# A change to a kernel

A Trainium2 kernel in raw Bass. Each change is traced through the code before it is run; then its result is given, and at the end why.

## The inputs

From the reference program:

~~~python
D_MODEL = 1024
BATCH = 1
SEQ = 512
DEPTH = 1
GRID_W = 64
CTX_LEN = 256
GLA_HEADS = 4
GLA_DK = 64
GLA_DV = 128
GLA_WIDTH = GLA_HEADS * GLA_DV
GATE_RANK = 16
GATE_NORMALIZER = 16.0
CHUNK = 64
POOL_WINDOWS = (2, 4, 8, 16)
POOL_GROUP = 128
POOL_WIDTH = POOL_GROUP * len(POOL_WINDOWS)
MIX_WIDTH = GLA_WIDTH + POOL_WIDTH
Q_COLS = GLA_HEADS * GLA_DK
K_COLS = GLA_HEADS * GLA_DK
V_COLS = GLA_WIDTH
G_COLS = GLA_WIDTH
A_COLS = 2 * GATE_RANK
P_COLS = POOL_WIDTH
OFF_K = Q_COLS
OFF_V = OFF_K + K_COLS
OFF_G = OFF_V + V_COLS
OFF_A = OFF_G + G_COLS
OFF_P = OFF_A + A_COLS
IN_COLS = OFF_P + P_COLS
N_GROUPS = 4
EXPERTS_PER_GROUP = 8
N_EXPERTS = N_GROUPS * EXPERTS_PER_GROUP
TOP_K_INNER = 2
D_EXPERT = 256
EPS = 1e-6
DEPTH_2 = 2
N_A_LAYERS = DEPTH_2 // 2
N_B_LAYERS = DEPTH_2 - N_A_LAYERS
GDN_HEADS = 8
GDN_DK = 128
GDN_DV = 128
GDN_KDIM = GDN_HEADS * GDN_DK
GDN_VDIM = GDN_HEADS * GDN_DV
QKV_DIM = 2 * GDN_KDIM + GDN_VDIM
CONV_WIDTH = 4
SB_HEADS = 8
def setup_inputs(seed=0):
    out = dict(first_inputs(seed))
    for name, value in second_inputs(seed + 1).items():
        if name != "x":
            out[name + "_2"] = value
    return out
def setup_inputs(seed=0):
    import zlib
    import numpy as np
    out = dict(_drawn_inputs(seed))
    spreads = {}
    factors = {'attn_norm_2': 5.377,
     'ffn_norm_2': 5.193,
     'gdn_o_gain_2': 8.0,
     'kv_norm_2': 23.134,
     'k_gain_2': 22.888,
     'sb_q_gain_2': 26.708}
    for name, (base, spread) in spreads.items():
        noise = np.random.default_rng([zlib.crc32(name.encode()), seed]).standard_normal(out[name].shape)
        drawn = base * np.exp(spread * noise) if base else spread * noise
        out[name] = __import__('jax').numpy.asarray(drawn.astype(out[name].dtype))
    for name, factor in factors.items():
        out[name] = (out[name] * factor).astype(out[name].dtype)
    return out
~~~

## The kernel

This version passes the check below. Parts that the changes do not touch are left out, as marked.

~~~python
from contextlib import ExitStack
import numpy as np
import concourse.bass as bass
from concourse import mybir
F32 = mybir.dt.float32
U8 = mybir.dt.uint8
F32R = mybir.dt.float32r
ALU = mybir.AluOpType
ACT = mybir.ActivationFunctionType
AX = mybir.AxisListType
P = 128
D = 1024
# ... lines 13 to 18 left out
SLOTS = 8
NEXP = 32
FF = 2816
FT = FF // P
# ... lines 23 to 37 left out
        self.at, n = {}, 0
# ... lines 39 to 88 left out
    blocks, at = [], {}
# ... lines 90 to 103 left out
def program(nc, xT, ctxT, stream, experts, small, params, heads8, wdec, table, windows, outT):
    with ExitStack() as ctx:
# ... lines 106 to 144 left out
        def load_blocks(sp, upto_block):
            upto_block = min(upto_block, STREAM.n)
            def one(b, i=None):
                s = b % SLOTS
                back = b - SLOTS + 1
                if i is None:
# ... lines 151 to 160 left out
            turns = (upto_block - issued[0]) // SLOTS
            if turns > 1:
                with sp.Fori(0, turns) as i:
                    for j in range(SLOTS):
                        one(issued[0] + j, i)
                issued[0] += turns * SLOTS
# ... lines 167 to 169 left out
        def block_here(pe, b, later=None):
            v = 16 * (b // SLOTS + 1)
            pe.wait_ge(block_in[b % SLOTS], v if later is None else later * 16 + v)
# ... lines 173 to 199 left out
        def norm(name, src, dst, gain, shift=None, n=T, also=None, loads=None):
            with ExitStack() as st:
# ... lines 202 to 204 left out
                with nc.Block() as block:
# ... lines 206 to 208 left out
                    def _(act):
# ... lines 210 to 213 left out
                        if shift is not None:
# ... lines 215 to 288 left out
        wd_zero, wd_in, wa_rounded, wa_split, w_rounded, w_split = (
# ... lines 290 to 296 left out
        with nc.Block() as block:
# ... lines 298 to 306 left out
            def _(pool):
# ... lines 308 to 311 left out
                for n, b in enumerate(ORDER):
# ... lines 313 to 318 left out
                    for h in range(2):
                        c = slice(h * 512, (h + 1) * 512)
                        pool.tensor_copy(w_hi[:, n % 2, c], ring[:, s, c]).then_inc(w_rounded, 1)
                        pool.wait_ge(w_rounded, 2 * n + h + 1)
                        pool.tensor_tensor(ring_lo[:, s, c], ring[:, s, c], w_hi[:, n % 2, c].bitcast(F32), ALU.subtract
                                           ).then_inc(w_split, 1)
            @block.tensor
            def _(pe):
# ... lines 327 to 333 left out
                def split_here(n, half=0):
                    pe.wait_ge(w_split, 2 * n + half + 1)
# ... lines 336 to 555 left out
            def _(ve):
# ... lines 557 to 591 left out
                def rest(lo, hi, src, k, c, rounded, done):
                    ve.wait_ge(rounded, k + 1)
# ... lines 594 to 923 left out
        def fast_project_out(name, act_in, first_block, gate, next_block, meanwhile=None, places=None):
            with ExitStack() as st:
                if places is None:
# ... lines 927 to 930 left out
                a_rounded, a_split, w_rounded, used, added = (
                    sem(f"{name}_{n}") for n in ("a_rounded", "a_split", "w_rounded", "used", "added"))
                with nc.Block() as block:
# ... lines 934 to 950 left out
                    def _(act):
                        def round_block(n):
# ... lines 953 to 956 left out
                            act.activation(w_hi[:, n % 2, :], ring[:, b % SLOTS, :], ACT.Copy).then_inc(w_rounded, 1)
# ... lines 958 to 963 left out
                    def _(ve):
                        def rest_of_block(n):
                            ve.wait_ge(w_rounded, n + 1)
# ... lines 967 to 974 left out
                        for n in range(KT):
# ... lines 976 to 978 left out
                            if gate is None:
# ... lines 980 to 983 left out
        def project_out(name, act_in, first_block, gate, next_block):
            added = sem(name + "_added")
            with nc.Block() as block:
# ... lines 987 to 994 left out
                def _(ve):
                    for n in range(KT):
                        ve.wait_ge(blocks_done, first_block + n + 1)
                        if gate is None:
# ... lines 999 to 1047 left out
        (o_a_rounded, o_a_split, o_w_rounded, o_used, o_added) = (
            sem(f"o_{n}") for n in ("a_rounded", "a_split", "w_rounded", "used", "added"))
# ... lines 1050 to 1085 left out
        with nc.Block() as block:
# ... lines 1087 to 1089 left out
            def _(sp):
# ... lines 1091 to 1147 left out
                with sp.Fori(2, later) as i:
# ... lines 1149 to 1167 left out
            def _(pe):
# ... lines 1169 to 1311 left out
                with pe.Fori(2, quads(pe)) as i:
                    two_pairs(i, later_heavy, later_down)
            @block.scalar
            def _(act):
# ... lines 1316 to 1358 left out
                with act.Fori(0, quads(act)) as i:
# ... lines 1360 to 1373 left out
            def _(pool):
# ... lines 1375 to 1410 left out
                turns = quads(pool)
# ... lines 1412 to 1416 left out
                with pool.Fori(0, turns) as i:
# ... lines 1418 to 1434 left out
            def _(ve):
# ... lines 1436 to 1593 left out
                with ve.Fori(0, quads(ve)) as i:
# ... lines 1595 to 1644 left out
        relay, h_rounded, h_split, w_rounded, w_split = (
# ... lines 1646 to 1657 left out
        with nc.Block() as block:
# ... lines 1659 to 1661 left out
            def turns(eng, one_turn, last):
                one_turn(0, None, False)
                with eng.Fori(0, HEADS // 2 - 2) as i:
# ... lines 1665 to 1672 left out
            def _(pe):
# ... lines 1674 to 1740 left out
                def one_turn(t, before, final):
                    def tile(u, j):
                        if before is not None:
# ... lines 1744 to 1748 left out
                        if before is None and n == 7:
                            pe.wait_ge(ab_cols, 1)
                        pe.wait_ge(w_split, t * 8 + n + 1)
# ... lines 1752 to 1756 left out
                    for u in range(2):
                        tile(u, 0)
                        tile(u, 1)
                        if before is not None:
                            sums(u, before)
                    if before is None:
# ... lines 1763 to 1766 left out
                turns(pe, one_turn, lambda before: [sums(u, before) for u in range(2)])
            @block.gpsimd
            def _(pool):
                def rest_of_block(t, n):
                    pool.wait_ge(w_rounded, t * 8 + n + 1)
                    s = (BG + n) % SLOTS
                    pool.tensor_tensor(ring_lo[:, s, :], ring[:, s, :], g_w[:, n % 4, :].bitcast(F32), ALU.subtract
                                       ).then_inc(w_split, 1)
# ... lines 1775 to 1783 left out
                with pool.Fori(0, HEADS // 2 - 1) as i:
# ... lines 1785 to 1787 left out
            def _(act):
                def round_block(t, n):
                    s = (BG + n) % SLOTS
                    act.wait_ge(block_in[s], t * 16 + 16 * ((BG + n) // SLOTS + 1))
                    act.activation(g_w[:, n % 4, :], ring[:, s, :], ACT.Copy).then_inc(w_rounded, 1)
# ... lines 1793 to 1842 left out
                def one_turn(t, before, final):
# ... lines 1844 to 1854 left out
                    for u in range(2):
                        block_used(2 * u)
                        block_used(2 * u + 1)
                        if before is not None:
                            roots(u, before)
                        for j in range(2):
                            silu(u, j)
                            act.wait_ge(silued[u], t * 3 + j + 1)
                            if before is not None:
# ... lines 1864 to 1872 left out
                turns(act, one_turn, lambda before: None)
            @block.vector
            def _(ve):
# ... lines 1876 to 1936 left out
                def one_turn(t, before, final):
# ... lines 1938 to 1950 left out
                    for u in range(2):
                        convolve(u, 0)
                        convolve(u, 1)
                        if before is not None:
                            normalise(u, before)
                    if before is None:
# ... lines 1957 to 1967 left out
                turns(ve, one_turn, last_means)
# ... lines 1969 to 1985 left out
        S = {n: [sem(f"i_{n}{u}") for u in range(2)] for n in names}
# ... lines 1987 to 1996 left out
        with nc.Block() as block:
# ... lines 1998 to 2102 left out
            def _(act):
# ... lines 2104 to 2115 left out
                def keep_kv(p, u):
                    h = 2 * p + u
                    act.wait_ge(S["kv_tr"][u], p + 1)
                    for a, bank, keep in ((1, 4 * u + 1, V), (2, 4 * u, K)):
                        if keep is K:
# ... lines 2121 to 2266 left out
                            read_products(p + 1, 0)
                            first_level(p + 1, 0)
                            read_products(p + 1, 1)
                        for u in range(2):
                            update(p, lv, u)
                        if more and lv == 2:
                            decays(p + 1, 0)
                        if more and lv == 3:
                            decays(p + 1, 1)
                        if more and lv == 4:
                            first_level(p + 1, 1)
                        if more and lv == 5:
                            keep_kd(p + 1, 0)
                        if more and lv == 6:
                            keep_kd(p + 1, 1)
        st.close()
        retire()
        st = gdn.enter_context(ExitStack())
        St = sb("St", [P, HEADS, P], on=st)
        vn = sb("vn", [P, HEADS, P], on=st)
        nrm = sb("on_rows", [P, P], on=st)
        eps = sb("on_eps", [P, 1], on=st)
        sqb, tz = (hctx[:, :, :].rearrange("p a b -> p (a b)")[:, n * D:(n + 1) * D].rearrange("p (h t) -> p h t", t=P)
                   for n in range(2))
        w_hi, w_lo = over("t_whi", [P, 2, 1024], F32R, "KD"), over("t_wlo", [P, 2, 1024], F32R, "KD", 8192)
        a_hi, a_lo = over("gdnout_ahi", [P, KT, T], F32R, "K"), over("gdnout_alo", [P, KT, T], F32R, "Q")
        BGO = STREAM["gdnout"].start
        hot = TABLES["hot"].start + 7
        s_zero, ws_done, vn_done, so_done, sd_done, o_squared, o_kept2 = (
            [sem(f"{n}{g}") for g in range(2)]
            for n in ("s_zero", "ws_done", "vn_done", "so_done", "sd_done", "o_squared", "o_kept2"))
        s_next = [sem(f"s_next{g}") for g in range(2)]
        eps_set, n_sum, n_root, n_inv, a_done, w_rounded, used, added = (
            sem(f"on_{n}") for n in ("eps_set", "sum", "root", "inv", "a_done", "w_rounded", "used", "added"))
        n_back, z_scaled, x_ready, x_rounded, x_split = (
            [sem(f"on_{n}{g}") for g in range(2)] for n in ("back", "z_scaled", "x_ready", "x_rounded", "x_split"))
        def hs(g):
            return slice(4 * g, 4 * g + 4)
        def chunk(n):
            return slice(n * P, (n + 1) * P)
        def four_heads(x):
            return x.rearrange("p (h e) -> p h e", h=4)
        t_places = (over("t_hhi", [P, KT, T], F32R, "St"), over("t_hlo", [P, KT, T], F32R, "Z"),
                    over("t_act", [P, FT, T], F32, "mix"), over("t_sq", [P, KT, T], F32, "hn"),
                    over("t_rs", [P, T], F32, "St", 16384), over("t_ahi", [P, 2, T], F32R, "St", 18432),
                    over("t_alo", [P, 2, T], F32R, "St", 22528))
        PLACES = (4, 5, 6, 7, 0, 1, 2, 3)
        class Part:
            def __init__(self, **made):
                self.tensor, self.scalar, self.vector, self.gpsimd = (
                    made[n] for n in ("tensor", "scalar", "vector", "gpsimd"))
                self.scalar_beside, self.vector_beside = made.get("scalar_beside"), made.get("vector_beside")
                self.signals = made["signals"]
        HT = T // 2
        x_first = (over("s_xhi", [P, 4, 4, HT], F32R, "St"), over("s_xlo", [P, 4, 4, HT], F32R, "Z"))
        x_more = over("s_xmore", [P, 4, 4, HT], F32R, "tab",
                      -(-(home["tab"] + 4 * TABLES["level"].start - 128) // 256) * 256 + 128 - home["tab"])
        x_last = over("s_xlast", [P, 2, 4, HT], F32R, "St", 18432)
        s_w = (over("s_wfirst", [P, 4, 2, 512], F32R, "hn"), over("s_wlast", [P, 3, 2, 512], F32R, "KD"))
        x_raw = (over("s_xraw", [P, 4, 4, HT], F32, "Z"), over("s_xlraw", [P, 2, 4, HT], F32, "St", 18432),
                 over("s_xmraw", [P, 4, 4, HT], F32, "tab",
                      -(-(home["tab"] + 4 * TABLES["level"].start - 128) // 256) * 256 + 128 - home["tab"]))
        s_raw = (over("s_wfraw", [P, 4, 2, 512], F32, "hn"), over("s_wlraw", [P, 3, 2, 512], F32, "KD"))
        d_w = over("d_w", [P, 2, 2, 1024], F32R, "hn")
        s_v = over("s_v", [P, 3, HT], F32, "mix", 4 * FT * T)
        def feed_forward(layer, came_used, came):
            act_, rs, a_hi, a_lo = (t_places[n] for n in (2, 4, 5, 6))
            sg = hctx[:, :, :].rearrange("p (a b) t -> p a (b t)", b=2)
            B0 = STREAM[f"gu{layer}"].start
            B1 = STREAM[f"down{layer}"].start
            names = ("x_ready", "x_formed", "x_rounded", "x_split", "squared", "added_up", "summed", "root",
                     "formed", "w_rounded", "w_split", "product", "moved", "kept", "u_made",
                     "g_scaled", "silu", "u_scaled", "act_ready", "a_rounded", "a_split", "row_done", "last_row",
                     "added")
            (x_ready, x_formed, x_rounded, x_split, squared, added_up, summed, root,
             formed, w_rounded, w_split, product, moved, kept, u_made,
             g_scaled, silu_done, u_scaled, act_ready, a_rounded, a_split, row_done, last_row,
             added) = (sem(f"ff_{n}{layer}") for n in names)
            TURN = 4
            turns = (FT - 2) // TURN
# ... lines 2347 to 2353 stand in the diff
            def at(count, i, each):
                return count if i is None else i * (TURN * each) + count
            def w_of(o, rest):
                return s_w[0][:, o, rest, :] if o < 4 else s_w[1][:, o - 4, rest, :]
            def x_hi(o):
                return x_first[0][:, o, :, :] if o < 4 else x_more[:, o - 4, :, :]
            def x_lo(o):
                return x_first[1][:, o, :, :] if o < 4 else x_last[:, o - 4, :, :] if o < 6 else x_more[:, 3, :, :]
            def x_of(o):
                return x_raw[0][:, o, :, :] if o < 4 else x_raw[1][:, o - 4, :, :] if o < 6 else x_raw[2][:, 3, :, :]
            def raw_w(o):
                return s_raw[0][:, o, 1, :] if o < 4 else s_raw[1][:, o - 4, 1, :]
            def out_of(p, o):
                return ps[:, 4 - 4 * (p % 2) + BANKS[o], 0:HT]
            def block(n, which, i):
                b = B0 + 2 * n + which
                return b % SLOTS, at(16 * (b // SLOTS + 1), i, 4)
            def weights(n, which, half):
                return ring[:, (B0 + 2 * n + which) % SLOTS, half * 512:(half + 1) * 512]
# ... lines 2373 to 2387 stand in the diff
                        pe.wait_ge(w_split, 5)
                    if o == 5:
                        pe.wait_ge(w_split, at(6 * p + 6, i, 6))
                        pe.wait_ge(u_made, at(2 * p + 1, i, 2))
                    if o == 6:
                        pe.wait_ge(blocks_done, at(B0 + 2 * p + 2, i, 2))
                    for k in range(4):
                        c = slice(k * P, (k + 1) * P)
                        for last, w, x in ((0, 0, x_hi(o)), (0, 1, x_hi(o)), (1, 0, x_lo(o))):
                            m = pe.matmul(out_of(p, o), w_of(o, w)[:, c], x[:, k, :], start=k == 0 and o in (0, 2) and w < 1
                                          and not last, stop=k == 3 and last == 1, skip_group_check=o not in (0, 2))
                    m.then_inc(product, 1)
                def one_pair(p, i=None):
                    for o in range(1, 6):
                        times(p, o, i)
                    times(p + 1, 0, i)
                    times(p, 6, i)
                for o in range(6):
                    pe.wait_ge(x_split, X_SPLIT[o])
                    times(0, o)
                    if o == 4:
                        pe.wait_ge(added_up, KT - 1)
                        pe.matmul(ps[:, 3, :], ones, sg[:, 0, :], start=True, stop=True).then_inc(summed, 1)
# ... lines 2411 to 2417 stand in the diff
                    times(FT - 1, o)
                for f in range(FT):
                    pe.wait_ge(blocks_done, B1 + f + 1)
                    pe.wait_ge(a_split, f + 1)
                    for n in PLACES:
                        if f == 0:
                            pe.wait_ge(act_ready, FT - 1 if n >= 4 else FT)
                        c = slice(n * P, (n + 1) * P)
                        m = three(pe, ps[:, n, :], d_w[:, f % 2, 0, c], d_w[:, f % 2, 1, c],
                                  a_hi[:, f % 2, :], a_lo[:, f % 2, :], f == 0, f == FT - 1)
                        if f == FT - 1:
                            m.then_inc(last_row, 1)
                    if f < FT - 1:
                        m.then_inc(row_done, 1)
            def round_down(act, f):
                b = B1 + f
                act.wait_ge(block_in[b % SLOTS], 16 * (b // SLOTS + 1))
                if f < 2:
                    act.wait_ge(product, done(FT - 1, 1 if f == 0 else 3))
                else:
                    act.wait_ge(row_done, f - 1)
                act.activation(d_w[:, f % 2, 0, :], ring[:, b % SLOTS, :], ACT.Copy).then_inc(w_rounded, 1)
            def rest_of_down(ve, f):
                ve.wait_ge(w_rounded, 7 * FT + f + 1)
                ve.tensor_tensor(d_w[:, f % 2, 1, :], ring[:, (B1 + f) % SLOTS, :], d_w[:, f % 2, 0, :].bitcast(F32),
                                 ALU.subtract).then_inc(blocks_done, 1)
            def round_row(act, f):
                if f >= 2:
                    act.wait_ge(row_done, f - 1)
                else:
                    act.wait_ge(product, done(FT - 1, S4))
                act.wait_ge(u_scaled, f + 1)
                act.activation(a_hi[:, f % 2, :], act_[:, f, :], ACT.Copy).then_inc(a_rounded, 1)
            def scale_row(ve, f):
                ve.wait_ge(act_ready, f + 1)
                ve.tensor_tensor(act_[:, f, :], act_[:, f, :], rs[:, :], ALU.mult).then_inc(u_scaled, 1)
            def rest_of_row(ve, f):
                ve.wait_ge(a_rounded, f + 1)
                ve.tensor_tensor(a_lo[:, f % 2, :], act_[:, f, :], a_hi[:, f % 2, :].bitcast(F32),
                                 ALU.subtract).then_inc(a_split, 1)
            def raw_of(k):
                return x_raw[0][:, 0:3:2, k, :] if k < 4 else x_raw[1][:, 0:2, k - 4, :]
            def scale_tile(act, k):
                act.wait_ge(came, k + 1)
                gain = col("ffn", 8 * layer + k)
                act.activation(raw_of(k), res[:, k, :].rearrange("p (h t) -> p h t", h=2), ACT.Copy, scale=gain
                               ).then_inc(x_ready, 1)
                if k < 4:
                    act.activation(x_hi(0)[:, k, :], res[:, k, 0:HT], ACT.Copy, scale=gain).then_inc(x_rounded, 1)
            def square_tile(act, k):
                if k >= 4:
                    act.wait_ge(added_up, k - 3)
                act.activation(sg[:, k and 1 + (k - 1) % 3, :], res[:, k, :], ACT.Square).then_inc(squared, 1)
            def round_x(act, o, formed_, part=slice(0, 4)):
                act.wait_ge(x_formed, formed_)
                act.activation(x_hi(o)[:, part, :], x_of(o)[:, part, :], ACT.Copy).then_inc(x_rounded, 1)
            def scalar_beside(act, n):
                scale_tile(act, n)
                square_tile(act, n)
                if n == 2:
                    for o in (A11, S3, S1, S2):
                        round_w(act, 0, o)
                if n == 4:
                    round_x(act, T1, 1)
                if n == 5:
                    round_x(act, T2, 2, slice(0, 2))
                    round_x(act, T3, 4, slice(0, 2))
            def round_w(act, n, o, i=None):
# ... lines 2486 to 2492 stand in the diff
                act.activation(w_of(o, 0), raw_w(o) if src is None else src, ACT.Copy).then_inc(w_rounded, 1)
            def start_second(act, p, i=None):
                act.wait_ge(product, at(done(p, 0), i, 7))
                act.activation(out_of(p, 1), out_of(p, 0), ACT.Copy).then_inc(moved, 1)
            def start_third(act, p, i=None):
                act.wait_ge(product, at(done(p, 1), i, 7))
                act.activation(out_of(p, 3), out_of(p, 1), ACT.Copy).then_inc(moved, 1)
            def keep(act, p, o, i=None):
                to = s_v[:, p % 2, :] if o == 1 else s_v[:, 2, :]
                act.wait_ge(product, at(done(p, o), i, 7))
                act.activation(to, out_of(p, o), ACT.Copy).then_inc(kept, 1)
            def gate(act, p, i=None):
                act.wait_ge(g_scaled, at(2 * p + 2, i, 2))
                act.activation(sg[:, p % 4, :], sg[:, p % 4, :], ACT.Silu).then_inc(silu_done, 1)
            def scalar(act):
                def one_pair(p, i=None):
                    start_third(act, p, i)
                    keep(act, p, 1, i)
                    round_w(act, p + 1, A11, i)
                    keep(act, p, 2, i)
                    if p == 1 and i is None:
                        gate(act, 0)
                    for o in (S3, S1, S2, A12):
                        round_w(act, p + 1, o, i)
                    start_second(act, p + 1, i)
                    gate(act, p, i)
                    round_w(act, p + 1, S4, i)
                    round_w(act, p + 1, A22, i)
                scale_tile(act, KT - 2)
                round_x(act, T2, 5, slice(2, 3))
                round_x(act, T3, 6, slice(2, 3))
                scale_tile(act, KT - 1)
                start_second(act, 0)
                round_x(act, T2, 8, slice(3, 4))
                round_x(act, T3, 9, slice(3, 4))
                square_tile(act, KT - 2)
                act.wait_ge(came_used, KT)
                round_w(act, 0, A12)
                round_x(act, B21, 10)
                square_tile(act, KT - 1)
                start_third(act, 0)
                keep(act, 0, 1)
                round_w(act, 0, S4)
                keep(act, 0, 2)
                round_x(act, B22, 10)
                round_w(act, 1, A11)
                round_w(act, 0, A22)
                round_x(act, T4, 10)
                act.wait_ge(root, 1)
# ... lines 2542 to 2550 stand in the diff
                    one_pair(1 + q)
                with act.Fori(1, turns) as i:
                    for q in range(TURN):
                        one_pair(1 + q, i)
                start_third(act, FT - 1)
                keep(act, FT - 1, 1)
                keep(act, FT - 1, 2)
                for f in range(2):
                    round_down(act, f)
                gate(act, FT - 1)
                for f in range(2):
                    round_row(act, f)
                for f in range(1, FT):
                    if f >= 2:
                        round_row(act, f)
                    if f + 1 < FT and f + 1 >= 2:
                        round_down(act, f + 1)
            def gpsimd(pool):
                pool.wait_ge(squared, 1)
                for k in range(1, KT):
                    pool.wait_ge(squared, k + 1)
                    if k > 1:
                        pool.wait_ge(added_up, k - 1)
                    pool.tensor_tensor(sg[:, 0, :], sg[:, 0, :], sg[:, 1 + (k - 1) % 3, :], ALU.add
                                       ).then_inc(added_up, 1)
            def form_x(ve, out, one, two, part):
                ve.tensor_tensor(x_of(out)[:, part, :], x_of(one)[:, part, :], x_of(two)[:, part, :], ALU.subtract).then_inc(x_formed, 1)
            def rest_of_x(ve, o, rounded, part=slice(0, 4)):
                ve.wait_ge(x_rounded, rounded)
                ve.tensor_tensor(x_lo(o)[:, part, :], x_of(o)[:, part, :],
                                 x_hi(o)[:, part, :].bitcast(F32), ALU.subtract).then_inc(x_split, 1)
# ... lines 2582 to 2603 stand in the diff
                    m.then_inc(blocks_done, 2)
                else:
                    m.then_inc(w_split, 1)
            def vector_beside(ve, n):
                if n == 2:
                    s, v = block(0, 0, None)
                    ve.wait_ge(block_in[s], v)
                    for o in (S3, S1, S2):
                        form(ve, 0, o)
                    for o in (A11, S3, S1, S2):
                        rest_of_w(ve, 0, o)
                if n == 4:
                    ve.wait_ge(x_ready, 4)
                    form_x(ve, T1, T3, B11, slice(0, 4))
                    rest_of_x(ve, B11, 4)
                if n == 5:
                    part = slice(0, 2)
                    ve.wait_ge(x_ready, 6)
                    ve.wait_ge(x_formed, 1)
                    form_x(ve, T2, B22, T1, part)
                    ve.wait_ge(x_formed, 2)
                    form_x(ve, T4, B21, T2, part)
                    form_x(ve, T3, B22, T3, part)
                    rest_of_x(ve, T2, 6, part)
                    rest_of_x(ve, T3, 7, part)
                if n == 6:
                    part = slice(2, 3)
                    ve.wait_ge(x_ready, 7)
                    form_x(ve, T2, B22, T1, part)
                    form_x(ve, T3, B22, T3, part)
                    ve.wait_ge(x_formed, 5)
                    form_x(ve, T4, B21, T2, part)
            def vector(ve, beside=None):
                def row_of(p, i, a, b):
                    return act_[:, p, a:b] if i is None else flat(act_[:, bass.ds(i * TURN + p, 1), a:b])
                def up_late(p, i=None):
                    ve.wait_ge(product, at(done(p, 3), i, 7))
                    ve.wait_ge(kept, at(2 * p + 2, i, 2))
                    ve.tensor_tensor(row_of(p, i, HT, T), s_v[:, 2, :], out_of(p, 3), ALU.add).then_inc(u_made, 1)
                def gate_early(p, i=None):
                    ve.wait_ge(product, at(done(p, 4), i, 7))
                    ve.tensor_tensor(sg[:, p % 4, 0:HT], out_of(p, 0), rs[:, 0:HT], ALU.mult).then_inc(g_scaled, 1)
                def gate_late(p, i=None):
                    ve.wait_ge(product, at(done(p, 5), i, 7))
                    ve.tensor_tensor(sg[:, p % 4, HT:T], out_of(p, 5), rs[:, HT:T], ALU.mult).then_inc(g_scaled, 1)
                def up_early(p, i=None):
                    ve.wait_ge(product, at(done(p, 6), i, 7))
                    ve.tensor_tensor(row_of(p, i, 0, HT), s_v[:, p % 2, :], out_of(p, 6), ALU.add).then_inc(u_made, 1)
                def gated(p, i=None):
                    ve.wait_ge(u_made, at(2 * p + 2, i, 2))
                    ve.wait_ge(silu_done, at(p + 1, i, 1))
                    ve.tensor_tensor(row_of(p, i, 0, T), row_of(p, i, 0, T), sg[:, p % 4, :], ALU.mult
                                     ).then_inc(act_ready, 1)
                def one_pair(p, i=None):
                    rest_of_w(ve, p + 1, A11, i)
                    form(ve, p + 1, S3, i)
                    up_late(p, i)
                    form(ve, p + 1, S1, i)
                    form(ve, p + 1, S2, i)
                    rest_of_w(ve, p + 1, S3, i)
                    rest_of_w(ve, p + 1, S1, i)
                    if p == 1 and i is None:
                        gated(0)
                    gate_early(p, i)
                    rest_of_w(ve, p + 1, A12, i)
                    gate_late(p, i)
                    form(ve, p + 1, S4, i)
                    rest_of_w(ve, p + 1, S2, i)
                    rest_of_w(ve, p + 1, S4, i)
                    up_early(p, i)
                    rest_of_w(ve, p + 1, A22, i)
                    gated(p, i)
                third, last = slice(2, 3), slice(3, 4)
                rest_of_x(ve, T2, 8, third)
                rest_of_x(ve, T3, 9, third)
                ve.wait_ge(x_ready, KT)
                form_x(ve, T2, B22, T1, last)
                form_x(ve, T3, B22, T3, last)
                ve.wait_ge(x_formed, 8)
                form_x(ve, T4, B21, T2, last)
                rest_of_x(ve, T2, 10, last)
                rest_of_x(ve, T3, 11, last)
                rest_of_x(ve, T1, 5)
                ve.wait_ge(w_split, 4)
                ve.tensor_tensor(raw_w(S4), weights(0, 0, 1), w_of(S2, 0).bitcast(F32), ALU.subtract
                                 ).then_inc(x_formed, 1)
                ve.wait_ge(x_formed, 11)
                ve.tensor_tensor(raw_w(S4), raw_w(S4), w_of(S2, 1).bitcast(F32), ALU.subtract).then_inc(formed, 1)
                rest_of_w(ve, 0, A12)
                rest_of_x(ve, B21, 12)
                up_late(0)
                rest_of_w(ve, 0, S4)
                rest_of_x(ve, B22, 13)
                ve.wait_ge(summed, 1)
                ve.tensor_scalar(rs[:, :], ps[:, 3, :], 1.0 / D, EPS, ALU.mult, ALU.add).then_inc(root, 1)
# ... lines 2699 to 2712 stand in the diff
                ve.wait_ge(root, 3)
                gate_early(0)
                gate_late(0)
                for q in range(TURN):
                    one_pair(1 + q)
                with ve.Fori(1, turns) as i:
                    for q in range(TURN):
                        one_pair(1 + q, i)
                p = FT - 1
                for f in range(2):
                    scale_row(ve, f)
                up_late(p)
                for f in range(2):
                    rest_of_down(ve, f)
                gate_early(p)
                gate_late(p)
                up_early(p)
                gated(p)
                for f in range(2):
                    rest_of_row(ve, f)
                scale_row(ve, 2)
                for f in range(1, FT):
                    if f >= 2:
                        rest_of_row(ve, f)
                        if f + 1 < FT:
                            scale_row(ve, f + 1)
                    if f + 1 < FT and f + 1 >= 2:
                        rest_of_down(ve, f + 1)
                for n, place in enumerate(PLACES):
                    ve.wait_ge(last_row, n + 1)
                    ve.tensor_tensor(res[:, place, :], ps[:, place, :], res[:, place, :], ALU.add
                                     ).then_inc(added, 1)
                    if beside is not None and n:
                        beside(ve, n - 1)
            return Part(tensor=tensor, scalar=scalar, vector=vector, gpsimd=gpsimd, scalar_beside=scalar_beside,
                        vector_beside=vector_beside, signals=(row_done, last_row, added))
        def last_heads(row_done, last_row, came):
            (copied, squared, summed, mean_read, rooted, inverted, normed, v_kept, h_rounded, h_split, w_rounded,
             used) = (sem(f"sb_{n}") for n in ("copied", "squared", "summed", "mean_read", "rooted", "inverted",
                                               "normed", "v_kept", "h_rounded", "h_split", "w_rounded", "used"))
            x_squared, x_added, x_summed, x_mean_read, x_eps_set, x_column, x_rooted = (
                sem(f"sb_x_{n}") for n in ("squared", "added", "summed", "mean_read", "eps_set", "column", "rooted"))
            h_hi, h_lo = t_places[0:2]
            kv_hi = over("t_kvhi", [P, KT, T], F32R, "mix")
            dead = home["tab"] + 4 * TABLES["level"].start
            kv_lo = over("t_kvlo", [P, KT, T], F32R, "tab", -(-(dead - 128) // 256) * 256 + 128 - home["tab"])
            sq_x = K
            x_mean = over("sb_mean", [P, T], F32, "St", 16384)
            x_eps = over("sb_eps", [P, 2, T], F32, "St", 18432)
            x_diag = over("sb_diag", [P, TT, P], F32, "St", 22528)
            x_inv = over("sb_inv", [P, TT, 1], F32, "St", 24576)
            sq = hctx[:, :, :].rearrange("p (j b) t -> p j (b t)", b=2)
            roots = [t_places[3][:, n, :] for n in range(8)]
            B2 = STREAM["sbq"].start
            TILES, BLOCKS = 2 * HEADS, 2 * HEADS + KT
            sums_after = {5: range(0, 4), 9: range(4, 8), 13: range(8, 12), 15: range(12, 16)}
            def bank(n):
                return ps[:, PLACES[n % 8], :]
            def tensor(pe):
                def sums(g):
                    for j in range(4):
                        pe.wait_ge(copied, 4 * g + j + 1)
                        pe.wait_ge(squared, 4 * g + j + 1)
                        pe.matmul(bank(4 * g + j), ones, sq[:, j, :], start=True, stop=True
                                  ).then_inc(summed, 1)
                for n in range(TILES):
                    g, j = n // 4, n % 4
                    if j == 2 and g:
                        sums(g - 1)
                    if g >= 2:
                        pe.wait_ge(mean_read, 4 * (g - 2) + j + 1)
                    if n == 7:
                        pe.wait_ge(x_mean_read, 1)
                    pe.wait_ge(blocks_done, B2 + n + 1)
                    x_hi, x_lo = (h_hi, h_lo) if n < HEADS else (kv_hi, kv_lo)
                    for i, k in enumerate(PLACES if n == 0 else range(KT)):
                        c = slice(k * P, (k + 1) * P)
                        if n in (0, HEADS):
                            pe.wait_ge(h_split, n + i + 1)
                        m = three(pe, bank(n), w_hi[:, n % 2, c], w_lo[:, n % 2, c],
# ... lines 2793 to 2807 left out
            def gpsimd(pool):
                pool.wait_ge(blocks_done, B2)
                for n in range(2):
                    pool.wait_ge(w_rounded, n + 1)
# ... lines 2812 to 2819 left out
            def round_block(act, n):
# ... lines 2821 to 2826 left out
                act.activation(w_hi[:, n % 2, :], ring[:, s, :], ACT.Copy).then_inc(w_rounded, 1)
# ... lines 2828 to 2872 left out
            def vector(ve):
# ... lines 2874 to 2890 left out
                def rest_of_block(n):
                    ve.wait_ge(w_rounded, n + 1)
# ... lines 2893 to 2931 left out
        with nc.Block() as block:
# ... lines 2933 to 2998 left out
            def _(ve):
# ... lines 3000 to 3024 left out
                def rest_of_block(n):
                    ve.wait_ge(w_rounded, n + 1)
# ... lines 3027 to 3079 left out
            def _(act):
                def round_block(n):
# ... lines 3082 to 3085 left out
                    act.activation(w_hi[:, n % 2, :], ring[:, b % SLOTS, :], ACT.Copy).then_inc(w_rounded, 1)
# ... lines 3087 to 3245 left out
        a_rounded, a_split, w_rounded, used, added, stored = (
            sem(f"sbout_{n}") for n in ("a_rounded", "a_split", "w_rounded", "used", "added", "stored"))
        ff1 = feed_forward(1, used, added)
        with nc.Block() as block:
# ... lines 3250 to 3273 left out
            def _(act):
                def round_block(n):
# ... lines 3276 to 3279 left out
                    act.activation(w_hi[:, n % 2, :], ring[:, b % SLOTS, :], ACT.Copy).then_inc(w_rounded, 1)
# ... lines 3281 to 3289 left out
            def _(ve):
                def rest_of_block(n):
                    ve.wait_ge(w_rounded, n + 1)
# ... lines 3293 to 3360 left out
~~~

## The check

Each version is built for the chip and then run in the instruction-level simulator with its race detector on. The run must end, and the outputs must be finite and agree with the reference within bounds. A version can fail by a data race, a semaphore race, a deadlock, NaN or inf, wrong values, a read of memory that it has not written, or a refusal by the build. The simulator fills memory that was never written with NaN and refuses most reads of bytes that still belong to an earlier tile. The race detector takes semaphore waits and drains, with what follows from them, as order. Queue order serves between TensorE's matmuls and transposes, except in the row-tile case below; on another engine it does not order a compute instruction's write after an earlier compute instruction's read, whatever the distance. It also counts as data races, when nothing orders them, two engines on one PSUM bank and 32-partition quadrant, reads included; two matmuls from different row tiles of one tiling mode into one bank and quadrant; and two Pool instructions in which different Q7 cores both read or both write the same 16 partitions, the cores being counted from each operand's start partition. A wait on an engine's compute instruction covers its earlier compute instructions. Most reads of SBUF or PSUM bytes last written under another tensor's name are refused, padding included.

## Change 1, to the kernel above

~~~diff
--- before.py
+++ after.py
@@ -2347,7 +2347,13 @@
             A11, S2, S3, S1, A12, S4, A22 = range(7)
             B11, T2, T3, T1, B21, B22, T4 = range(7)
             BANKS = (0, 1, 3, 2, 0, 2, 3)
-            ROUNDED = (1, 4, 2, 3, 5, 6, 7)
+            PAIR_ONE = (S2, S3, S1, A12)
+            FORMED = ((S3, S1, S2, S4), (S1, S2, S3, S4))
+            def rounded(n, o, i):
+                order = (A11, *(PAIR_ONE if n == 1 and i is None else (S3, S1, S2, A12)), S4, A22)
+                return order.index(o) + 1
+            def formed_as(n, o, i):
+                return at(4 * n + FORMED[n == 1 and i is None].index(o) + 1, i, 4)
             def done(p, o):
                 return max(7 * p, 1) if o == 0 else 7 * p + 7 + (p < FT - 1) if o == 6 else 7 * p + 1 + o
             X_SPLIT = (1, 6, 7, 8, 9, 10, 11)
@@ -2373,15 +2379,17 @@
             def tensor(pe):
                 def times(p, o, i=None):
                     if o == 0:
-                        if p >= 2:
+                        if p >= 2 or i is not None:
                             pe.wait_ge(g_scaled, at(2 * p - 2, i, 2))
                             pe.wait_ge(u_made, at(2 * p - 2, i, 2))
                         pe.wait_ge(w_split, at(6 * p + 1, i, 6))
                     if o == 1:
-                        pe.wait_ge(w_split, at(6 * p + 5 if p else 4, i, 6))
+                        pe.wait_ge(w_split, 4 if p == 0 else 8 if p == 1 and i is None else at(6 * p + 5, i, 6))
                         pe.wait_ge(moved, at(2 * p + 1, i, 2))
-                    if o == 2 and p == 1:
+                    if o == 2 and p == 1 and i is None:
                         pe.wait_ge(root, 1)
+                    if 2 <= o <= 4 and p == 1 and i is None:
+                        pe.wait_ge(w_split, 7 + o)
                     if o == 3:
                         pe.wait_ge(moved, at(2 * p + 2, i, 2))
                     if o == 4 and p == 0:
@@ -2411,7 +2419,9 @@
                 times(1, 0)
                 pe.wait_ge(x_split, X_SPLIT[6])
                 times(0, 6)
-                with pe.Fori(0, turns) as i:
+                for q in range(TURN):
+                    one_pair(1 + q)
+                with pe.Fori(1, turns) as i:
                     for q in range(TURN):
                         one_pair(1 + q, i)
                 for o in range(1, 7):
@@ -2486,7 +2496,7 @@
                 if o == A11:
                     act.wait_ge(block_in[block(n, 0, i)[0]], block(n, 0, i)[1])
                 if o in (S3, S1, S2, S4):
-                    act.wait_ge(formed, at(4 * n + (S3, S1, S2, S4).index(o) + 1, i, 4))
+                    act.wait_ge(formed, formed_as(n, o, i))
                 if o in (A11, A12, A22) and n:
                     act.wait_ge(product, at(done(n - 1, o), i, 7))
                 src = {A11: weights(n, 0, 0), A12: weights(n, 0, 1), A22: weights(n, 1, 1)}.get(o)
@@ -2542,9 +2552,10 @@
                 act.activation(rs[:, :], rs[:, :], ACT.Ln).then_inc(root, 1)
                 act.wait_ge(root, 2)
                 act.activation(rs[:, :], rs[:, :], ACT.Exp, scale=-0.5).then_inc(root, 1)
-                for o in (S3, S1, S2, A12):
+                round_w(act, 1, S2)
+                start_second(act, 1)
+                for o in (S3, S1, A12):
                     round_w(act, 1, o)
-                start_second(act, 1)
                 round_w(act, 1, S4)
                 round_w(act, 1, A22)
                 for q in range(TURN):
@@ -2582,22 +2593,23 @@
             def form(ve, n, o, i=None):
                 if n:
                     ve.wait_ge(product, at(done(n - 1, o), i, 7))
-                if o == S3:
+                if o == FORMED[n == 1 and i is None][0]:
                     s, v = block(n, 1, i)
                     ve.wait_ge(block_in[s], v)
+                if o == S3:
                     one, two, op = weights(n, 0, 0), weights(n, 1, 0), ALU.subtract
                 if o == S1:
                     one, two, op = weights(n, 1, 0), weights(n, 1, 1), ALU.add
                 if o == S2:
-                    ve.wait_ge(formed, at(4 * n + 2, i, 4))
+                    ve.wait_ge(formed, formed_as(n, S1, i))
                     one, two, op = raw_w(S1), weights(n, 0, 0), ALU.subtract
                 if o == S4:
-                    ve.wait_ge(formed, at(4 * n + 3, i, 4))
+                    ve.wait_ge(formed, formed_as(n, S2, i))
                     one, two, op = weights(n, 0, 1), raw_w(S2), ALU.subtract
                 ve.tensor_tensor(raw_w(o), one, two, op).then_inc(formed, 1)
             def rest_of_w(ve, n, o, i=None):
                 src = {A11: weights(n, 0, 0), A12: weights(n, 0, 1), A22: weights(n, 1, 1)}.get(o)
-                ve.wait_ge(w_rounded, at(7 * n + ROUNDED[o], i, 7))
+                ve.wait_ge(w_rounded, at(7 * n + rounded(n, o, i), i, 7))
                 m = ve.tensor_tensor(w_of(o, 1), raw_w(o) if src is None else src,
                                      w_of(o, 0).bitcast(F32), ALU.subtract)
                 if o == A22:
@@ -2699,14 +2711,14 @@
                 rest_of_w(ve, 1, A11)
                 rest_of_w(ve, 0, A22)
                 rest_of_x(ve, T4, 14)
-                form(ve, 1, S3)
                 form(ve, 1, S1)
                 form(ve, 1, S2)
+                form(ve, 1, S3)
+                rest_of_w(ve, 1, S2)
                 rest_of_w(ve, 1, S3)
                 rest_of_w(ve, 1, S1)
+                form(ve, 1, S4)
                 rest_of_w(ve, 1, A12)
-                form(ve, 1, S4)
-                rest_of_w(ve, 1, S2)
                 rest_of_w(ve, 1, S4)
                 up_early(0)
                 rest_of_w(ve, 1, A22)
~~~

### Trace

1. The diff, hunk by hunk.
- Hunk 1: `ROUNDED` becomes `rounded(n, o, i)`, with order A11,S2,S3,S1,A12,S4,A22 for peeled pair 1. `formed_as` gives the `formed` counts, with order S1,S2,S3,S4 for pair 1.
- Hunk 2: PE waits in `times` on `w_split` and `root`, for peeled pair 1; the condition for those on `g_scaled` and `u_made` gains `or i is not None`.
- Hunk 3: PE peels the first turn, p=1..4, and loops `pe.Fori(1, turns)`.
- Hunk 4: the `formed` wait of `round_w` uses `formed_as`.
- Hunk 5: ACT rounds S2 of pair 1 first, then runs `start_second(act, 1)`, then S3, S1, A12.
- Hunk 6: `form` waits for the block at the first form in order; `rest_of_w` uses `rounded`.
- Hunk 7: VE order for pair 1 becomes form S1,S2,S3; rest S2,S3,S1; form S4; rest A12,S4.

2. Do the `w_rounded` counts name the right rounds? Pair 0 gives A11,S3,S1,S2 (4), A12 (5), S4 (6). Then `round_w(act, 1, A11)` is 7 and `round_w(act, 0, A22)` is 8. `rest_of_w(ve, 1, A11)` waits for 7+1=8 and pair 0's A22 waits for 7; both are done by 8. Pair 1 continues S2=9, S3=10, S1=11, A12=12, S4=13, A22=14. `rounded` gives 7+2=9 for S2, 10, 11, 12, 13, 14. Pair 2 returns to S3,S1,S2,A12, which is the order in ACT's `one_pair`. The counts agree.

3. `formed`: pair 0 makes 4. Pair 1 makes S1=5, S2=6, S3=7, S4=8. `formed_as(1, S1)` = 4+0+1 = 5, S2 = 6, S3 = 7, S4 = 8. `form(S2)` waits for 5, and `round_w(1,S2)` waits for 6. Pair 2 is S3=9, S1=10, S2=11, S4=12, in the order of `one_pair`. Block arrival: the first form is now S1, which reads block (1,1) and waits for it. S2 and S3 also read block (1,0), which ACT waited for before rounding 7; VE passed `w_rounded` 8. This closes.

4. `w_split`: pair 0 gives 6 (its A22 increments `blocks_done`), then A11 of pair 1 is 7. The new VE order gives S2=8, S3=9, S1=10, A12=11, S4=12. `times(1,1)` waits for 8; `times(1,2)`, `(1,3)`, `(1,4)` wait for `7 + o` = 9, 10, 11; `times(1,5)` waits for 6+6=12. For p=2 the order is A11,S3,S1,A12,S2,S4, so 6p+5 covers all but S4. Each PE read meets its own split.

5. Loop counts: FT=22, TURN=4, so turns=5. The peel does p=1..4; i=1..4 does 5..20; p=21 follows the loop. At i=1,q=0, `times(1,1,i)` waits for 24+11=35, which is 6·5+5. The `or i is not None` changes nothing here, since `one_pair` only calls `times(p+1,0,i)` with p+1≥2. The middle and last trips use the same formula.

6. Can ACT stall at the earlier `start_second(act, 1)`? It waits for `product` ≥ done(1,0)=7. PE issues `times(0,0..5)` as 1 to 6 and `times(1,0)` as 7. That needs `w_split` 7, which VE reaches after `w_rounded` 8, a round ACT finished before. `moved` becomes 3 there, and `times(1,1)` waits for 3. Out bank 1 for p=1 is copied from bank 0. No cycle appears. VE at `form(1,S4)` waits for product done(0,5)=6, already due.

7. Where do S2's raw bytes live when S4 reads them? `raw_w(o)` is `s_raw[0][:, o, 1, :]`, and `w_of(o, 1)` is `s_w[0][:, o, 1, :]`. Both are `over(..., [P, 4, 2, 512], ..., "hn")` at the same place, named `s_wfraw` and `s_wfirst`. For S2 (o=1) both are bytes 6144 to 8191 of the area. So `rest_of_w` works in place: it reads raw S2 under `s_wfraw` and writes the low half over it under `s_wfirst`.

8. Before the change VE ran `form(ve, 1, S4)` and then `rest_of_w(ve, 1, S2)`. Now `rest_of_w(ve, 1, S2)` comes first, then S3 and S1, then `form(ve, 1, S4)`. That form still takes `one, two, op = weights(n, 0, 1), raw_w(S2), ALU.subtract`. Is raw S2 kept anywhere else? Nothing rewrites `raw_w(S2)` between; the next writer is pair 2's form. So the read finds bytes last written as `s_wfirst`, through the name `s_wfraw`. Such a read is refused. Were it allowed, S4 would be A12 minus the small rounding remainder of S2, not A12 minus S2.

9. Pair 0 shows the form this situation needs: its S4 is made after S2's split and subtracts `w_of(S2, 0)` and then `w_of(S2, 1)`, under the `s_wfirst` name. Pair 1 does not.

10. Is the read also unordered? `form(1,S4)` waits for `product` 6 and `formed` 6; the rests between wait for `w_rounded` 10 and 11. None follows from the completion of `rest_of_w(1,S2)`, whose increment is `w_split` 8. The Trainium skill's VectorE page says the DRAIN does not make a same-engine read after write safe, so there is also a race by bytes. However, the kernel that passes has an aliased pair on this engine, `form(S4)` reading raw S2 and then `rest_of_w(S2)` writing it, with no wait covering the form. So it is uncertain that the detector joins the two names.

11. Is S1 safe? `form(1,S2)` reads raw S1 before `rest_of_w(1,S1)`, which waits for `w_rounded` 11. ACT's S2 round, before that, waited for `formed` 6. This is ordered.

12. Weighing: the semaphore counts all hold and no deadlock shows. The fault, certain on every schedule, is `form(ve, 1, S4)` reading `raw_w(S2)` after the split has overwritten it under another name. The forecast is a refused read of another tensor's bytes. A data race on the same two instructions is the next candidate, and wrong values come behind it.

Verdict before the run: it reads memory that it has not written, or goes out of bounds (chance of passing: 3 in 100).

### Result

The version failed with a data race.

~~~text
RaceCondition: Single-core race (core 0)
READ(s_wfraw_8450) without proper synchronization with prior op WRITE(s_wfirst_8445) which is DVE instruction #923, but this READ is only synchronized with DVE instructions through #922.
Prior Instruction I-11492 : DVE TensorTensor wait:S[ff_w_rounded0]>=9 out=[dt.float32r@s_wfirst_8445_set+1536:[[4096, 128], [1, 512]]] in=[dt.float32@s_wfraw_8450_set+1536:[[4096, 128], [1, 512]], dt.float32@s_wfirst_8445_set+1024:[[4096, 128], [1, 512]]] op=AluOpType.subtract  update:S[ff_w_split0]++1
Current Instruction I-11499 : DVE TensorTensor wait:S[ff_formed0]>=6 out=[dt.float32@s_wlraw_8451_set+1536:[[3072, 128], [1, 512]]] in=[dt.float32@ring_set+2560:[[8192, 128], [1, 512]], dt.float32@s_wfraw_8450_set+1536:[[4096, 128], [1, 512]]] op=AluOpType.subtract  update:S[ff_formed0]++1
~~~

## Trying a fix

Steps 8 and 10 found it: #923 writes `s_wfirst` at +1536 in `rest_of_w(ve, 1, S2)`; `form(ve, 1, S4)`, behind only `ff_formed0` 6, reads `s_wfraw` there. S4 needs raw S2, so it must precede the split, which then waits for `formed` 8.

~~~diff
--- before.py
+++ after.py
@@ -2715,8 +2715,9 @@
                 form(ve, 1, S2)
                 form(ve, 1, S3)
+                form(ve, 1, S4)
+                ve.wait_ge(formed, 8)
                 rest_of_w(ve, 1, S2)
                 rest_of_w(ve, 1, S3)
                 rest_of_w(ve, 1, S1)
-                form(ve, 1, S4)
                 rest_of_w(ve, 1, A12)
                 rest_of_w(ve, 1, S4)
~~~

S4 is now taken from raw S2, and `formed` 8 orders that read before the in-place split. The `formed` order S1, S2, S3, S4 and the `w_split` order S2, S3, S1, A12, S4 stay. The earlier form needs `product` 6, whose producer `times(0, 5)` depends only on vector work already issued, so no cycle appears. The remaining risk is a second fault of change 1 that the stopped run hid. Chance of passing: 88 in 100.

The patched version passed the check.

The run confirms the patch, a cure; it was not run on a chip. No run tested `ve.wait_ge(formed, 8)` alone; the starting kernel and `one_pair` pass without it. Early S2 splitting now follows the S4 form. "behind only `ff_formed0` 6" omits `product` 6; "must precede" overstates: pair 0 forms S4 from S2's halves. "depends only on vector work" omits the scalar copies behind `moved` 2.

## Why change 1 failed

Change 1 put the split before the form. The form's waits are for `product` 6, which PE signals before any wait for `w_split` 8, and for `formed` 6. The two rests between them wait for `w_rounded` 10 and 11; ACT's S3 round waits for `formed` 7, made by `form(ve, 1, S3)`, just before the split in VE's order. Cover ends there. The split's own increment, `w_split` 8, is not waited on by the Vector engine.

The deciding rule is the check's: order comes from semaphore waits and drains, and queue order serves between TensorE's matmuls and transposes, except in the row-tile case; here it did not serve a read after a write on the Vector engine. Before the change no such read existed, because pair 1's S4 was formed before S2's split.

A chip would be harmed by the code's own arithmetic: in queue order S4 would subtract S2's rounding remainder instead of S2 (not run). The stale-tail measurement on the Trainium skill's VectorE page concerns consecutive operations; two stand between here.

The trace in hindsight. Steps 7 to 10 reached the right pair; step 12 ranked the report wrongly. Step 10 discounted the race, and step 12 kept it only as the next candidate: "it is uncertain that the detector joins the two names". Its ground was the passing order, `form(ve, 1, S4)` and then `rest_of_w(ve, 1, S2)`. That is a write after a read and says nothing about a read after a write. The message shows that the detector joins `s_wfraw` and `s_wfirst` for the latter.

Step 10 had already named what decides: `w_rounded` 10 and 11 do not follow from `w_split` 8. The refusal by name was also backed by the check's text, but the run reported the race and stopped there.

The patched version lacks the overwritten read, so the second faults named, the refused read and the wrong S4, go too. Its wait for `formed` 8 covers S4's read before the split's write. The starting kernel has that pair with no printed wait covering the read; why the check accepts it there is not shown. The counts in steps 2 to 5 hold.

To carry over. When a write in place is moved, list every later reader of the old bytes on any engine, and follow the waits and drains before each reader back to see whether they cover the write; if they do not, expect a race report. A wait that covers it ends only the race: a reader that needs the old bytes must come before the write, or its value must come from elsewhere, for example from what the write leaves, as pair 0 does.
